# A change to a kernel

A Trainium2 kernel in Tile. Each change is traced through the code before it is run; then its result is given, and at the end why.

## The inputs

From the reference program:

~~~python
D_MODEL = 2048
BATCH = 1
SEQ = 512
DEPTH = 1
HEAD_DIM = 64
Q_BLOCK = 128
RMS_EPS = 1e-6
MASK_VALUE = -1e30
ALIBI_MAX_EXP = 8.0
FOX_HEADS = 7
NSA_HEADS = 8
NSA_KV_GROUPS = 2
NSA_CMP_LEN = 32
NSA_CMP_STRIDE = 16
NSA_SEL_BLOCK = 64
NSA_TOP_N = 16
NSA_WINDOW = 512
NSA_FORCE_SCORE = 1e4
DIL_CONFIGS = ((128, 1), (512, 4), (2048, 16))
DIL_HEADS_PER_GROUP = 3
DIL_HEADS = DIL_HEADS_PER_GROUP * len(DIL_CONFIGS)
DIFF_HEADS = 4
DIFF_QK_DIM = 64
DIFF_V_DIM = 2 * DIFF_QK_DIM
MIX_WIDTH = (FOX_HEADS + NSA_HEADS + DIL_HEADS) * HEAD_DIM + DIFF_HEADS * DIFF_V_DIM
D_FF = ((8 * D_MODEL + 3 * 256 - 1) // (3 * 256)) * 256
NSA_KV = NSA_KV_GROUPS * HEAD_DIM
N_IN = sum(w for _, w in IN_SPLITS)
kernel_name = 'hybrid_parallel_head_decoder'
_drawn_inputs = setup_inputs
def setup_inputs(seed: int = 0) -> dict:
    key = jax.random.key(seed)
    ks = jax.random.split(key, 18)
    D = D_MODEL
    def nrm(k, shape, scale):
        return jax.random.normal(k, shape, jnp.float32) * scale
    return {
        'x': nrm(ks[0], (BATCH, SEQ, D), 1.0),
        'c': nrm(ks[1], (BATCH, D), 1.0),
        'ada_w': nrm(ks[2], (DEPTH, D, 6 * D), 0.5 * D ** -0.5),
        'ada_b': nrm(ks[3], (DEPTH, 6 * D), 0.02),
        'norm_mix_g': 1.0 + nrm(ks[4], (DEPTH, D), 0.02),
        'norm_ffn_g': 1.0 + nrm(ks[5], (DEPTH, D), 0.02),
        'w_in': nrm(ks[6], (DEPTH, D, N_IN), D ** -0.5),
        'fox_f_bias': 3.0 + nrm(ks[7], (DEPTH, FOX_HEADS), 0.5),
        'nsa_cmp_w1': nrm(ks[8], (DEPTH, 2, NSA_CMP_LEN * HEAD_DIM, HEAD_DIM), (NSA_CMP_LEN * HEAD_DIM) ** -0.5),
        'nsa_cmp_w2': nrm(ks[9], (DEPTH, 2, HEAD_DIM, HEAD_DIM), 1.5 * HEAD_DIM ** -0.5),
        'nsa_cmp_pos': nrm(ks[10], (DEPTH, 2, NSA_CMP_LEN, HEAD_DIM), 0.1),
        'diff_lambda': nrm(ks[11], (DEPTH, 4, DIFF_QK_DIM), 0.1),
        'diff_subln_g': 1.0 + nrm(ks[12], (DEPTH, DIFF_V_DIM), 0.02),
        'w_out': nrm(ks[13], (DEPTH, MIX_WIDTH, D), MIX_WIDTH ** -0.5),
        'ffn_w_gate': nrm(ks[14], (DEPTH, D, D_FF), D ** -0.5),
        'ffn_w_up': nrm(ks[15], (DEPTH, D, D_FF), D ** -0.5),
        'ffn_w_down': nrm(ks[16], (DEPTH, D_FF, D), D_FF ** -0.5),
        'final_norm_g': 1.0 + nrm(ks[17], (D,), 0.02),
    }
def setup_inputs(seed=0):
    import zlib
    import numpy as np
    out = dict(_drawn_inputs(seed))
    spreads = {}
    factors = {'norm_mix_g': 8.0,
     'norm_ffn_g': 8.0,
     'fox_f_bias': 3.723,
     'nsa_cmp_pos': 8.0,
     'diff_lambda': 4.813,
     'diff_subln_g': 42.997,
     'final_norm_g': 8.208}
    for name, (base, spread) in spreads.items():
        noise = np.random.default_rng([zlib.crc32(name.encode()), seed]).standard_normal(out[name].shape)
        drawn = base * np.exp(spread * noise) if base else spread * noise
        out[name] = __import__('jax').numpy.asarray(drawn.astype(out[name].dtype))
    for name, factor in factors.items():
        out[name] = (out[name] * factor).astype(out[name].dtype)
    return out
~~~

## The kernel

This version passes the check below. Parts that the changes do not touch are left out, as marked.

~~~python
import math
from collections import deque
from contextlib import ExitStack
import numpy as np
import concourse.bass as bass
import concourse.tile as tile
from concourse import mybir
from concourse._compat import with_exitstack
from concourse.masks import make_identity
F32 = mybir.dt.float32
F32R = mybir.dt.float32r
AF = mybir.ActivationFunctionType
OP = mybir.AluOpType
AX = mybir.AxisListType
S, D, DFF, NIN = 512, 2048, 5632, 5919
KT = D // 128
TB = S // 128
HD = 64
EPS = 1e-6
NEG = -1e30
FOX_Q, FOX_K, FOX_V, FOX_F = 0, 448, 896, 1344
NSA_Q, CMP_K, GATE = 1351, 1863, 2631
DIL_Q, DIL_K, DIL_V = 2655, 3231, 3807
DIFF_Q, DIFF_K, DIFF_V = 4383, 4895, 5407
NSA_SLOPE = [float(np.float32(2.0 ** (-8.0 * h / 8))) for h in range(1, 9)]
DIL_SLOPE = [float(np.float32(2.0 ** (-8.0 * h / 9))) for h in range(1, 10)]
DIFF_SLOPE = [float(np.float32(2.0 ** (-8.0 * h / 4))) for h in range(1, 5)]
LAM_INIT = 0.8 - 0.6 * math.exp(-0.0)
class Stream:
    def __init__(self, nc, pool, raw_bufs, split_bufs):
        self.nc, self.pool = nc, pool
        self.items, self.loaded, self.his, self.los, self.pos = [], 0, 0, 0, 0
        self.rb, self.sb, self.high, self.low = raw_bufs, split_bufs, deque(), deque()
    def add(self, nk, ncol, parts, views=None, patch=None, use=None, keep=False):
        self.items.append(dict(nk=nk, ncol=ncol, parts=parts, views=views, patch=patch, use=use, keep=keep))
    def load(self, n):
        nc = self.nc
        while self.loaded < min(n, len(self.items)):
            it = self.items[self.loaded]
            raw = self.pool.tile([128, 512], F32, name="wraw", tag="wraw", bufs=self.rb)
            for r0, src in it.get("rows", ()):
                nc.sync.dma_start(raw[r0:r0 + 64], src)
            dst = raw[:, 0:it["nk"] * it["ncol"]].rearrange("p (k c) -> p k c", k=it["nk"])
            for c0, w, src in it["parts"]:
                nc.sync.dma_start(dst[:, :, c0:c0 + w], src)
            it["raw"] = raw
            self.loaded += 1
    def split_hi(self, n):
        nc = self.nc
        while self.his < min(n, len(self.items)):
# ... lines 51 to 56 left out
            else:
                it["hi"] = self.pool.tile([128, 512], F32R, name="whi", tag="whi", bufs=self.sb)
# ... lines 59 to 66 left out
    def split_lo(self, n):
        nc = self.nc
        self.split_hi(n)
        while self.los < min(n, len(self.items)):
# ... lines 71 to 77 left out
            else:
                while self.low:
                    self.low.popleft()()
                it["lo"] = self.pool.tile([128, 512], F32R, name="wlo", tag="wlo", bufs=self.sb)
# ... lines 82 to 88 left out
    def get(self):
        while True:
            it = self.items[self.pos]
            self.split_lo(self.pos + 1)
            self.pos += 1
            if not it["use"]:
                return it.pop("hi"), it.pop("lo"), it["nk"], it["ncol"]
    def ahead(self):
        n, p, q = 0, self.pos, self.pos
        while p < len(self.items) and n < self.sb - 2:
            if not self.items[p]["use"]:
                n, q = n + 1, p
            p += 1
        self.split_lo(q)
        self.split_hi(p)
class Pump:
    def __init__(self, width, held, base):
        self.width, self.held, self.base = width, held, base
        self.waiting, self.active, self.chain = deque(), [], deque(maxlen=6)
        self.now, self.credit, self.n, self.ended, self.turned = 0.0, 0.0, 0, {0}, 0.0
    def add(self, prep, steps, after=0, chained=False, wait=0.0, early=0):
        self.n += 1
        u = dict(prep=prep, steps=steps, n=self.n, after=after, chained=chained, wait=wait, done=0, due=0.0)
        self.waiting.insert(max(0, len(self.waiting) - early), u)
        return self.n
    def prepare(self, n):
        for u in list(self.waiting)[0:n]:
            if u["prep"]:
                u["prep"]()
                u["prep"], u["due"] = None, self.now + u["wait"]
# ... lines 119 to 131 left out
    def more(self):
        return any(u["chained"] for u in self.waiting)
# ... lines 134 to 152 left out
    def force(self):
        raise RuntimeError("attention's steps wait for each other")
# ... lines 155 to 167 left out
    def run(self, us, ratio, most=1.5):
        self.now += us
        self.credit = min(self.credit + us * ratio, most)
        while self.credit > 0 and self.step(True):
            pass
    def until(self, n):
        while n not in self.ended and self.step():
            pass
    def drain(self):
        while self.step():
            pass
BASE = 0.5
EARLY = 2
GAP = 1.0
WAIT, DWAIT = 2, 3
CMPW = (4.0, 4.0)
TURN = 1.5
RATIOS = [1.4] * 11
TAIL_RATIO = 1.1
DIRECT = 10
FOX_DIL = [("f0", "f1"), ("f2", "f3"), ("f4", "f5"), ("f6", "d2"), ("d0", "d1"), ("d3", "d4"), ("d6", "d7"), ("d5", "d8")]
def _cols(which, head):
    base = {"qf": FOX_Q, "kf": FOX_K, "vf": FOX_V, "qd": DIL_Q, "kd": DIL_K, "vd": DIL_V}[which + head[0]]
    return (HD, base + HD * int(head[1]))
PROJ = [([("k", 0), ("k", 1), ("k", 2)], [(384, FOX_K)]), ([("v", 0), ("v", 1), ("v", 2)], [(384, FOX_V)])]
# ... lines 193 to 195 left out
EARLY_K = 14
OUT_GROUPS = [(0, 3, 0, EARLY_K), (3, 2, 0, EARLY_K), (0, 3, EARLY_K, KT), (3, 2, EARLY_K, KT), (5, 3, 0, KT), (8, 4, 0, KT),
              (12, 4, 0, KT)]
FFN_CHUNKS = [range(4 * i, min(4 * i + 4, DFF // 256)) for i in range(6)]
FFN_ORDER = []
# ... lines 201 to 206 left out
def block_kernel(ctx: ExitStack, tc: tile.TileContext, a, out):
    nc = tc.nc
    w_in, ada_w, ada_b = a["w_in"], a["ada_w"], a["ada_b"]
    x, c = a["x"], a["c"]
    ctx.enter_context(tc.manual_schedule())
    const = ctx.enter_context(tc.tile_pool(name="const", bufs=1))
    dram = ctx.enter_context(tc.tile_pool(name="dram", bufs=1, space=bass.MemoryType.DRAM))
    psum = ctx.enter_context(tc.tile_pool(name="psum", bufs=1, space=bass.MemoryType.PSUM))
    main = ctx.enter_context(tc.tile_pool(name="main", bufs=1))
    ms = Stream(nc, main, 7, 6)
    before_ffn = ctx.enter_context(ExitStack())
    qk_pool = before_ffn.enter_context(tc.tile_pool(name="qk", bufs=1))
    def bank(tag, bufs=1):
        return psum.tile([128, 512], F32, name="ps_" + tag, tag=tag, bufs=bufs)
    def acc_bank():
        return bank("acc", 3)
    def mm(o, l, r, start, stop):
        nc.tensor.matmul(o, l, r, start=start, stop=stop)
    def mm3(o, lh, ll, rh, rl, first, last):
        mm(o, lh, rh, first, False)
        mm(o, lh, rl, False, False)
        mm(o, ll, rh, False, last)
    def rows(src, r0, nk, c0, ncol, ld):
        return bass.AP(tensor=src.tensor, offset=src.offset + r0 * ld + c0,
                       ap=[[ld, 128], [128 * ld, nk], [1, ncol]])
    ident = const.tile([128, 128], F32, name="ident")
    make_identity(nc, ident)
    ones = const.tile([128, 128], F32, name="ones")
    nc.vector.memset(ones, 1.0)
    esel = const.tile([128, 2], F32, name="esel")
# ... lines 237 to 240 left out
    start_pool = early.enter_context(tc.tile_pool(name="start", bufs=1))
    def uv_tile(pool):
        return pool.tile([128, S], F32, name="uv", tag="uv", bufs=2)
# ... lines 244 to 247 left out
    QK_BUFS = 14
    def qk_tile(dt=F32):
        return qk_pool.tile([128, S], dt, name="qk", tag="qk", bufs=QK_BUFS)
    ADA_BUFS = 6
    def ada_tile():
        return start_pool.tile([128, 4, 256], F32, name="adar", tag="adar", bufs=ADA_BUFS)
# ... lines 254 to 257 left out
    for i in range(2, 16):
        xn.append(qk_tile())
        nc.sync.dma_start(xn[i], x[0, 128 * (i // 4):128 * (i // 4) + 128, 512 * (i % 4):512 * (i % 4) + 512])
    nc.gpsimd.dma_start(vecs[0:96], ada_b.rearrange("l (j p) -> (l j) p", p=128))
    nc.gpsimd.dma_start(vecs[96:112], a["norm_mix_g"].rearrange("l (j p) -> (l j) p", p=128))
    nc.gpsimd.dma_start(vecs[112:128], a["norm_ffn_g"].rearrange("l (j p) -> (l j) p", p=128))
    wf = const.tile([128, KT, 7], F32, name="wf")
    nc.gpsimd.dma_start(wf, rows(w_in, 0, KT, FOX_F, 7, NIN))
    fb = const.tile([128, 7], F32, name="fb")
    nc.gpsimd.dma_start(fb, a["fox_f_bias"][0:1, :].to_broadcast([128, 7]))
    nc.scalar.dma_start(lv, a["diff_lambda"])
    gsub = const.tile([128, 1], F32, name="gsub")
    nc.gpsimd.dma_start(gsub, a["diff_subln_g"].rearrange("l p -> p l"))
    def iota(t, pattern, base, cm):
        nc.gpsimd.iota(t, pattern=pattern, base=base, channel_multiplier=cm,
                       allow_small_or_imprecise_dtypes=True)
    def keep(t, pattern, base, cm, fill):
        nc.gpsimd.affine_select(t, t, pattern=pattern, compare_op=OP.is_ge, fill=fill, base=base,
                                channel_multiplier=cm)
    tri = const.tile([128, 128], F32, name="tri")
    nc.gpsimd.memset(tri, 0.0)
    keep(tri, [[-1, 128]], 0, 1, NEG)
    triu = const.tile([128, 128], F32, name="triu")
    nc.gpsimd.memset(triu, 1.0)
    keep(triu, [[1, 128]], 0, -1, 0.0)
    Tc = const.tile([128, TB, 32], F32, name="Tc")
    iota(Tc, [[-1024, TB], [128, 32]], 248, -8)
    keep(Tc, [[128, TB], [-16, 32]], -31, 1, NEG)
    rv = const.tile([128, TB], F32, name="rv")
    nc.gpsimd.memset(rv, 1.0)
    keep(rv[:, 0:1], [[0, 1]], -31, 1, 0.0)
    ccol = const.tile([128, 16], F32, name="ccol")
    vcol = const.tile([128, 128], F32, name="vcol")
    b1p = const.tile([128, 2, 16], F32, name="b1p")
    A1 = const.tile([128, 16], F32, name="A1")
    H1 = const.tile([128, 16], F32, name="H1")
    G1 = const.tile([128, 16], F32, name="G1")
    A2 = const.tile([128, 16], F32, name="A2")
    H2 = const.tile([128, 16], F32, name="H2")
    ls = const.tile([1, 4], F32, name="ls")
    def columns():
        nc.scalar.activation(ce, cT, AF.Exp, scale=-1.0)
        nc.vector.tensor_scalar(ce, ce, 1.0, None, op0=OP.add)
        nc.vector.reciprocal(ce, ce)
        nc.vector.tensor_tensor(ce, ce, cT, OP.mult)
        nc.vector.tensor_tensor(lm, lv[:, 0:4:2], lv[:, 1:4:2], OP.mult)
        nc.vector.tensor_reduce(ls[:, 0:2], lm, axis=AX.X, op=OP.add)
        nc.scalar.activation(ls[:, 0:2], ls[:, 0:2], AF.Exp)
        nc.scalar.activation(rs1[:, 0:1], ones[:, 0:1], AF.Sqrt)
        nc.vector.tensor_tensor(ls[:, 2:3], ls[:, 1:2], ls[:, 0:1], OP.subtract)
        nc.vector.tensor_scalar(ls[:, 2:3], ls[:, 2:3], -LAM_INIT, None, op0=OP.add)
        nc.vector.tensor_copy(ls[:, 3:4], ls[:, 2:3])
    def columns_turned():
        pb = bank("pt", 2)
        nc.tensor.transpose(pb[:, 0:16], ce, ident[0:16, 0:16])
        nc.vector.tensor_copy(ccol, pb[:, 0:16])
        pb = bank("pt", 2)
        nc.tensor.transpose(pb[:, 0:128], vecs, ident)
        mm(pb[:, 128:130], ones[0:1, :], ls[:, 2:4], True, True)
        nc.vector.tensor_copy(vcol, pb[:, 0:128])
        nc.vector.tensor_copy(nlam, pb[:, 128:129])
    nlam = const.tile([128, 1], F32, name="nlam")
    ada_r = []
    def ada_load():
        n = len(ada_r)
        if n < 64:
            kp, sec, jq = n // 8, 1 - n % 2, (n % 8) // 2
            t = ada_tile()
            nc.sync.dma_start(t, rows(ada_w, 512 * jq, 4, sec * D + 256 * kp, 256, 6 * D))
            ada_r.append(t)
    for _ in range(ADA_BUFS - 1):
        ada_load()
    xT = start_pool.tile([128, KT, S], F32, name="xT")
    xTd = [dram.tile([128, S], F32, name=f"xTd{k}") for k in range(KT)]
    ssq = const.tile([128, TB, 4], F32, name="ssq")
    rs1 = const.tile([128, TB], F32, name="rs1")
    for t in range(TB):
        for g in range(4):
# ... lines 336 to 343 left out
            else:
                nc.vector.tensor_copy(dst, src)
            if g == 0 or g == 2 and t % 2:
                nc.vector.tensor_tensor_reduce(xt, xt, xt, 1.0, 0.0, OP.mult, OP.add, accum_out=ssq[:, t, g:g + 1])
            else:
# ... lines 349 to 353 left out
    def rstd_of(ss, n):
        nc.vector.tensor_scalar(ss, ss, 1.0 / n, EPS, op0=OP.mult, op1=OP.add)
        nc.scalar.activation(ss, ss, AF.Sqrt)
        nc.vector.reciprocal(ss, ss)
    rb = start_pool.tile([128, S], F32, name="rb")
    uh = [None] * KT
    ul = [None] * KT
    def u_tiles(k):
        uh[k] = main.tile([128, S], F32R, name="uh", tag="uh", bufs=KT)
        ul[k] = main.tile([128, S], F32R, name="ul", tag="ul", bufs=KT)
    def u_hi(pool, k, src, rb, A, H):
        u_tiles(k)
        v = uv_tile(pool)
        nc.vector.scalar_tensor_tensor(v, src, A[:, k:k + 1], rb, op0=OP.mult, op1=OP.mult)
        nc.scalar.activation(uh[k], v, AF.Identity, bias=H[:, k:k + 1])
        return lambda: nc.vector.scalar_tensor_tensor(ul[k], v, H[:, k:k + 1], uh[k].bitcast(F32), op0=OP.add,
                                                      op1=OP.subtract)
    def ada_do(kp):
        pb = bank("pv")
        pb2 = bank("sc", 2) if kp == 0 else None
        ac = start_pool.tile([128, 256], F32, name="ac", tag="ac", bufs=1)
        for jq in range(4):
            ws, wh = ada_r[8 * kp + 2 * jq], ada_r[8 * kp + 2 * jq + 1]
            for q in range(4):
                mm(pb[32 * q:32 * q + 32, 0:256], ccol[:, 4 * jq + q:4 * jq + q + 1].to_broadcast([128, 32]),
                   ws[:, q, :], jq == 0, jq == 3)
                if pb2 is not None:
                    mm(pb2[32 * q:32 * q + 32, 0:256], ccol[:, 4 * jq + q:4 * jq + q + 1].to_broadcast([128, 32]),
                       wh[:, q, :], jq == 0, jq == 3)
            ada_load()
# ... lines 384 to 391 left out
        R = start_pool.tile([128, 256], F32, name="R", tag="R", bufs=1)
# ... lines 393 to 406 left out
    mixd = [dram.tile([128, S], F32, name=f"mixd{i}") for i in range(16)]
    cumd = dram.tile([8, S], F32, name="cumd")
    wdd = dram.tile([9, S], F32, name="wdd")
    G2 = {}
    mh, ml = [None] * 16, [None] * 16
    def ada_chunks():
        late = []
        def piece(sec, q, j, box):
            def use(raw):
                if j == 0:
                    box["acc"] = const.tile([128, 512], F32, name="aacc", tag="aacc", bufs=2)
                    nc.vector.tensor_scalar(box["acc"], raw, ccol[:, 0:1], None, op0=OP.mult)
                else:
                    nc.vector.scalar_tensor_tensor(box["acc"], raw, ccol[:, j:j + 1], box["acc"], op0=OP.mult, op1=OP.add)
                if j == 3 and late:
                    late.pop()()
                if j == 15:
                    late.append(lambda: finish(sec, q, box["acc"]))
            return use
        def finish(sec, q, acc):
# ... lines 427 to 442 left out
        for sec in (2, 3, 4, 5):
            for q in range(4):
                box = {}
                for j in range(16):
                    yield lambda sec=sec, q=q, j=j, box=box: ms.add(
                        1, 512, [(0, 512, rows(ada_w, 128 * j, 1, sec * D + 512 * q, 512, 6 * D))],
                        use=piece(sec, q, j, box))
        yield lambda: ms.add(1, 512, [], use=lambda raw: late.pop()())
    spare = [lambda: bank("pt", 2)]
    ada_more = ada_chunks()
    def add_ada(n):
        for _ in range(n):
            f = next(ada_more, None)
            if f:
                f()
    def mix_use(k):
        def use(raw):
            mh[k] = main.tile([128, S], F32R, name="uh", tag="uh", bufs=KT)
            ml[k] = main.tile([128, S], F32R, name="ul", tag="ul", bufs=KT)
            if 7 <= k < 12:
                r = slice(64 if k == 7 else 0, 128)
                nc.vector.tensor_tensor(raw[r], raw[r], mix_w.pop()[r], OP.mult)
            def high():
                nc.scalar.copy(mh[k], raw)
            def low():
                nc.vector.tensor_tensor(ml[k], raw, mh[k].bitcast(F32), OP.subtract)
            if 7 <= k < 12:
                return high, low
            high()
            return None, low
        return use
    mix_w = []
    def mix_items(k):
        if 7 <= k < 12:
            r = (2 * k - 15, 2 * k - 14)
            ms.add(1, 512, [], use=mix_w.append, keep=True)
            ms.items[-1]["rows"] = [(64 * i, wdd[h:h + 1, :].to_broadcast([64, S])) for i, h in enumerate(r) if h >= 0]
        ms.add(1, 512, [(0, 512, mixd[k][:, None, :])], use=mix_use(k), keep=7 <= k < 12)
    def main_items():
        n = 0
        for names, cols in PROJ:
            for k in range(KT):
                c0, ps = 0, []
                for w, c in cols:
                    ps.append((c0, w, rows(w_in, 128 * k, 1, c, w, NIN)))
                    c0 += w
                ms.add(1, 384, ps)
                add_ada(k % 8 < 6)
                while names is PROJ[-1][0] and n < k - 5:
                    mix_items(n)
                    n += 1
        for d0, nd, ka, kb in OUT_GROUPS:
            for k in range(ka, kb):
                ms.add(1, 128 * nd, [(0, 128 * nd, rows(a["w_out"], 128 * k, 1, 128 * d0, 128 * nd, D))])
                while n < min(12, k + 11):
                    mix_items(n)
                    n += 1
                add_ada(d0 != 5 or k > 6)
        for chunk in FFN_ORDER:
            if chunk[0] == "gu":
                for k in range(KT):
                    ms.add(1, 512, [(0, 256, rows(a["ffn_w_gate"], 128 * k, 1, 256 * chunk[1], 256, DFF)),
                                    (256, 256, rows(a["ffn_w_up"], 128 * k, 1, 256 * chunk[1], 256, DFF))])
                    add_ada(chunk[1] > 0)
            else:
                for dc in range(4):
                    for f in chunk[1]:
                        ms.add(1, 512, [(0, 512, rows(a["ffn_w_down"], 128 * f, 1, 512 * dc, 512, D))])
    def f_patch(k):
        def patch(hi, lo):
            if lo is None:
                nc.scalar.copy(hi[:, 280:287], wf[:, k, :])
                return
            nc.vector.tensor_tensor(lo[:, 280:287], wf[:, k, :], hi[:, 280:287].bitcast(F32), OP.subtract)
        return patch
    def start_banks():
        return [acc_bank() for _ in range(3)] + [bank("sc", 2), bank("sc", 2), bank("pt", 2), bank("pt", 2)]
    by_group = [(lambda t: t.rearrange("p (s t c) -> p t s c", s=2, t=4),
                 lambda t: t.rearrange("p (t s c) -> p t s c", s=2, t=4))]
    order = [(1, k) for k in range(8)] + [(2, k) for k in range(8)] + [(1, k) for k in range(8, 16)] + \
            [(2, k) for k in range(8, 16)]
# ... lines 524 to 532 left out
    RING_ORDER = {1: (6, 3, 5, 0, 1, 2, 4), 2: (0, 1, 4, 2, 5, 3, 6)}
# ... lines 534 to 541 left out
    def ada_step():
        while plan and plan[0][0] <= slot[0]:
            next(plan.popleft()[1])
        slot[0] += 1
# ... lines 546 to 551 left out
    dg = uv_tile(start_pool).rearrange("p (t c) -> p t c", t=TB)
    nc.vector.tensor_tensor(dg, ident[:, None, :].to_broadcast([128, TB, 128]),
                            rs1[:, :, None].to_broadcast([128, TB, 128]), OP.mult)
    mm(pb, ones, dg.rearrange("p t c -> p (t c)"), True, True)
    nc.scalar.copy(rb, pb)
# ... lines 557 to 565 left out
    for n, (s, k) in enumerate(order):
# ... lines 567 to 575 left out
        if k == 7:
            part[s] = [None] * 7
            for i in RING_ORDER[s]:
# ... lines 579 to 583 left out
                part[s][i] = p
        if s == 2 and k >= 8:
            for j in (2 * (k - 8), 2 * (k - 8) + 1):
                nc.sync.dma_start(xTd[j], xT[:, j, :])
        if k == 15:
            for i in range(7):
# ... lines 590 to 592 left out
    att = att_stack.enter_context(tc.tile_pool(name="att", bufs=1))
    cmp_k, cmp_v, slc_k, slc_vT, win_k, win_vT, gfT = part[1]
    nsa_q, fox_q = part[2][0:4], part[2][4:7]
    T8 = att.tile([128, 512], F32, name="T8")
    iota(T8, [[8, 512]], -8 * 384, -8)
    keep(T8, [[-1, 512]], 384, 1, NEG)
    T0 = att.tile([128, 256], F32, name="T0")
# ... lines 600 to 602 left out
    T1 = att.tile([128, 128], F32, name="T1")
    iota(T1, [[32, 128]], 0, -32)
    keep(T1, [[-1, 128]], 0, 1, NEG)
    T2 = att.tile([128, 128], F32, name="T2")
# ... lines 607 to 610 left out
    def att_tile(tag, bufs, shape=(128, 512)):
        return att.tile(list(shape), F32, name="at_" + tag, tag=tag, bufs=bufs)
    def v_tile():
        return att_tile("v", 5)
    def b_tile():
        return att_tile("b", 4)
    def stage_tile():
        return att_tile("stage", 2)
    pump = Pump(6, [(0, 2, 2), (2, 3, 2)], BASE)
    def unit(subs, pv, cols, start=True, stop=True, weight=None, extra=None, fin=None, save=()):
# ... lines 621 to 637 left out
        nc.vector.reciprocal(st[:, 6:8], st[:, 4:6])
        if weight is not None:
            nc.vector.tensor_tensor(st[:, 6:8], st[:, 6:8], weight, OP.mult)
        for i, sb in enumerate(subs):
            m = sb["n"]
            nc.vector.tensor_scalar(ps[i][:, 0:m], ps[i][:, 0:m], st[:, 6 + i:7 + i], None, op0=OP.mult)
        for i, h, b in save:
            nc.gpsimd.tensor_copy(dmx[:, h, b:b + 1], st[:, i:i + 1])
            nc.gpsimd.tensor_copy(dzz[:, h, b:b + 1], st[:, 4 + i:5 + i])
        yield 0, 2.4 + 1.7e-3 * n
        pts = []
        for i, sb in enumerate(subs):
# ... lines 650 to 653 left out
            pt = att_tile("pT", 4)
            (nc.vector.tensor_copy if i and m > 128 else nc.scalar.copy)(pt[:, 0:m], pb[:, 0:m])
            pts.append(pt)
        pump.turned = pump.now + TURN + 1e-3 * n
        yield 0.9e-3 * n, 2.0
        if "o" not in pv:
            pv["o"] = bank("pv")
        o = pv["o"]
        for j in range(max(sb["n"] for sb in subs) // 128):
            for i, sb in enumerate(subs):
                h, nb = sb["half"], sb["n"] // 128
                if j < nb:
                    mm(o[64 * h:64 * h + 64, cols], sb["v"](j), pts[i][:, 128 * j:128 * j + 128],
                       start and j == 0, stop and j == nb - 1)
        if extra:
            extra(o)
# ... lines 670 to 672 left out
    def cost_of(n):
        return 0.43 * max(n, 256) / 512 if n > 128 else 0.22
    def plain_score(q, k, s, cols, keys):
        r = slice(64 * s, 64 * s + 64)
        return lambda o: mm(o, q()[r, cols], k()[r, keys], True, True)
    def split_score(d, kk, lo, s, cols, keys):
        def go(o):
            mm(o, d()[s][:, cols], kk()[s][:, keys], True, False)
            mm(o, lo()[s][:, cols], kk()[s][:, keys], False, True)
        return go
    def split_keys(k, kk):
        for s in range(2):
            r, t = slice(64 * s, 64 * s + 64), slice(64 - 64 * s, 128 - 64 * s)
            kk.append(qk_tile(F32R))
            nc.scalar.copy(kk[s][r], k[r])
            nc.vector.tensor_tensor(kk[s][t], k[r], kk[s][r].bitcast(F32), OP.subtract)
            yield 0, GAP
    def twice_queries(q, d):
        for s in range(2):
            d.append(qk_tile(F32R))
            for t in range(2):
                nc.scalar.copy(d[s][64 * t:64 * t + 64], q[64 * s:64 * s + 64])
            yield 0, GAP
    low = [[att.tile([128, S], F32R, name=f"lo{i}{s}") for s in range(2)] for i in range(2)]
    for pair in low:
        for s in range(2):
            nc.gpsimd.memset(pair[s][64 - 64 * s:128 - 64 * s].bitcast(F32), 0.0)
    def low_queries(q, d):
        lo = low.pop(0)
        low.append(lo)
        for s in range(2):
            r = slice(64 * s, 64 * s + 64)
            nc.vector.tensor_tensor(lo[s][r], q[r], d[s][r].bitcast(F32), OP.subtract)
        return lo
    def store_heads(o, heads):
# ... lines 708 to 718 left out
        for h, m, _ in heads:
            nc.gpsimd.dma_start(mixd[m // 2][64 * (m % 2):64 * (m % 2) + 64, :], sg[64 * h:64 * h + 64, :])
    def prep_once(f):
        done = []
        def g():
            if not done:
                done.append(1)
                f()
        return g
    G = att_tile("G", 1, (128, TB, 24))
# ... lines 729 to 772 left out
    def turn(src, dst):
        while pump.now < pump.turned:
            yield 0, pump.turned - pump.now
        pb = bank("pt", 2)
        for j in range(TB):
            nc.tensor.transpose(pb[:, 128 * j:128 * j + 128], src[:, 128 * j:128 * j + 128], ident)
        nc.vector.tensor_copy(dst, pb)
        pump.turned = pump.now + TURN
        yield from ()
        return 0.44, 0
# ... lines 783 to 790 left out
    for s in range(2):
        for hf in range(2):
            nc.sync.dma_start(w1t[s][hf].rearrange("p (j o) -> p j o", o=64),
                                a["nsa_cmp_w1"][0, s, 1024 * hf:1024 * hf + 1024, :].rearrange("(j p) o -> p j o", p=128))
    nc.sync.dma_start(w2t[64:128], a["nsa_cmp_w2"][0, 1])
    for hf in range(2):
        nc.sync.dma_start(w2d[:, 64 * hf:64 * hf + 64], a["nsa_cmp_w2"][0, 0])
    nc.sync.dma_start(cp, a["nsa_cmp_pos"].rearrange("l s (j r) d -> (l s j) (r d)", r=2))
    nc.vector.memset(kcT, 0.0)
    def compress():
# ... lines 801 to 845 left out
    def cmp_attention():
        pcs, sts, sTs = [], [], []
        for g in range(2):
            bt = b_tile().rearrange("p (i a c) -> p i a c", i=TB, a=4)
            for r in range(4):
                nc.gpsimd.tensor_scalar(bt[:, :, r, :], Tc, NSA_SLOPE[4 * g + r], None, op0=OP.mult)
            pb = bank("sc", 2)
            for r in range(4):
# ... lines 854 to 858 left out
        for g in range(2):
# ... lines 860 to 870 left out
            nc.vector.tensor_reduce(m, p3, axis=AX.X, op=OP.max)
            nc.vector.tensor_tensor(p3, p3, m[:, :, None].to_broadcast([128, 16, 32]), OP.subtract)
            nc.scalar.activation(p, p, AF.Exp, scale=0.125)
            pcs.append(p)
            sts.append(m)
            yield 0.44, CMPW[0]
        for g in range(2):
# ... lines 878 to 881 left out
            z4 = z.rearrange("p (i a) -> p i a", i=TB)
            nc.vector.tensor_tensor(z4, z4, rv[:, :, None].to_broadcast([128, TB, 4]), OP.mult)
            nc.vector.tensor_tensor(z4, z4, G[:, :, 12 * g:12 * g + 12:3], OP.mult)
            nc.vector.tensor_tensor(p3, p3, z[:, :, None].to_broadcast([128, 16, 32]), OP.mult)
            yield 0, CMPW[1]
        for g in range(2):
# ... lines 888 to 898 left out
    compressed = pump.add(None, compress())
    kks, ds, los = {}, {}, {}
    def split_nsa_keys():
        for b, k in enumerate((slc_k, win_k)):
            kks[b] = []
            yield from split_keys(k, kks[b])
        ds[0] = []
        yield from twice_queries(nsa_q[0], ds[0])
        return 0, 0
    pump.add(None, split_nsa_keys(), compressed)
    cmp_end = pump.add(None, cmp_attention(), compressed)
    def split_nsa_queries(t):
        while t == 0 and len(ds.get(t, ())) < 2:
            yield 0, GAP
        if t not in ds:
            ds[t] = []
            yield from twice_queries(nsa_q[t], ds[t])
        los[t] = low_queries(nsa_q[t], ds[t])
        yield 0, 1.5
        return 0, 0
    def alibi(slopes, T):
        tiles = []
        def prep():
            for sl in slopes:
                t = b_tile()
                n = T.shape[-1]
                nc.gpsimd.tensor_scalar(t[:, 0:n], T, sl, None, op0=OP.mult)
                tiles.append(t)
        return tiles, prep_once(prep)
    def nsa_pair(t):
# ... lines 929 to 931 left out
        for i in range(TB):
            for b, (kT, v) in enumerate(((slc_k, slc_v), (win_k, win_v))):
                n = 128 * (i + 1)
                cols = slice(128 * i, 128 * i + 128)
                subs = [dict(score=split_score(lambda: ds[t], lambda b=b: kks[b], lambda: los[t], s, cols, slice(0, n)),
                             n=n, half=s, cost=cost_of(n),
                             bias=lambda s=s, i=i: tiles[s][:, 384 - 128 * i:512],
                             v=lambda j, s=s, v=v: v[:, 128 * j + 64 * s:128 * j + 64 * s + 64]) for s in range(2)]
                def extra(o, t=t, cols=cols):
                    for s in range(2):
                        mm(o[64 * s:64 * s + 64, cols], vc4[32 * t:32 * t + 32, s, :], pTc[32 * t:32 * t + 32, s, cols],
                           False, True)
                last = b == 1 and i == TB - 1
                pump.add(prep, unit(subs, pv, cols, start=b == 0, stop=False,
                                    weight=G[:, i, 3 * t + 1 + b:3 * t + 14 + b:12], extra=extra if b else None,
                                    fin=(lambda o, t=t: store_heads(o, [(0, 7 + t, 0), (1, 11 + t, 0)])) if last else None), split, True, 1.5)
    for t in range(4):
        nsa_pair(t)
    nsa_end = pump.n
    pd = {(w, p): dram.tile([128, S], F32, name=f"pd_{w}{p}") for w in "qkv" for p in range(8 + DIRECT - 7)}
    PERM = (None, 4, 16)
    def order_of(p, half):
        if p >= 8 or FOX_DIL[p][half][0] == "f":
            return 0
        return int(FOX_DIL[p][half][1]) // 3
    def permuted(eng, dst, src, g):
        if g == 0:
            eng(dst, src)
        else:
            eng(dst.rearrange("p (r m) -> p r m", r=PERM[g]), src.rearrange("p (m r) -> p r m", r=PERM[g]))
    def keep_tile(key, pb):
        t = att_tile("kt", 3)
        g = [order_of(key[1], s) for s in range(2)]
        if g[0] == g[1]:
            permuted(nc.scalar.copy, t, pb, g[0])
        else:
            for s in range(2):
                r = slice(64 * s, 64 * s + 64)
                permuted(nc.scalar.copy, t[r], pb[r], g[s])
        nc.gpsimd.dma_start(pd[key], t)
    dmx = att_tile("dmx", 1, (128, 9, TB))
    dzz = att_tile("dzz", 1, (128, 9, TB))
    def fetch(p, box):
        def prep():
            for w in "vkq":
                box[w] = qk_tile()
                nc.gpsimd.dma_start(box[w], pd[w, p])
        return prep_once(prep)
    def turn_box(box, split, first=None, wait=5.0, last=WAIT):
        if first:
            first()
            yield 0, wait
        box["vn"] = v_tile()
        yield from turn(box["v"], box["vn"])
        yield 0.44, GAP
        if split:
            box["d"], box["kk"] = [], []
            yield from twice_queries(box["q"], box["d"])
            yield from split_keys(box["k"], box["kk"])
            box["lo"] = low_queries(box["q"], box["d"])
            yield 0, last
        return 0, 0
    def score_of(box, split, s, cols, keys):
        if split:
            return split_score(lambda: box["d"], lambda: box["kk"], lambda: box["lo"], s, cols, keys)
        return plain_score(lambda: box["q"], lambda: box["k"], s, cols, keys)
    def add_pair(p):
        box, pv = {}, {}
        split = p < 5
        turned = pump.add(fetch(p, box) if p else None, turn_box(box, split, None if p else fetch(p, box)), wait=5.0,
                          early=EARLY if p else 0)
        heads = [(h[0], int(h[1])) for h in FOX_DIL[p]]
        C = [None, None]
        for i in range(TB):
            cols = slice(128 * i, 128 * i + 128)
            subs, bs, save = [], [None, None], []
            def prep(i=i, bs=bs):
                for s, (kind, h) in enumerate(heads):
                    if kind == "f":
                        if C[s] is None:
                            C[s] = att_tile("c", 2)
                            nc.sync.dma_start(C[s], cumd[h:h + 1, :].to_broadcast([128, S]))
                        n = 128 * (i + 1)
                        t = b_tile()
                        nc.gpsimd.tensor_scalar(t[:, 0:n], C[s][:, 0:n], cq8[:, i, h:h + 1], None, op0=OP.add)
                        nc.gpsimd.tensor_tensor(t[:, n - 128:n], t[:, n - 128:n], tri, OP.add)
                        bs[s] = t
                    else:
                        if C[s] is None:
                            T = (T0, T1, T2)[h // 3]
                            C[s] = b_tile()
                            nc.gpsimd.tensor_scalar(C[s][:, 0:T.shape[-1]], T, DIL_SLOPE[h], None, op0=OP.mult)
                        bs[s] = C[s]
            for s, (kind, h) in enumerate(heads):
                if kind == "f":
                    k0, c0 = 0, 0
                elif h < 3:
                    k0 = max(0, i - 1)
                    c0 = 128 * (1 - (i - k0))
                else:
                    k0, c0 = i, 0
                n = 128 * (i + 1 - k0)
                subs.append(dict(score=score_of(box, split, s, cols, slice(128 * k0, 128 * (i + 1))), n=n, half=s,
                                 cost=cost_of(n),
                                 bias=lambda s=s, bs=bs, c0=c0, n=n: bs[s][:, c0:c0 + n],
                                 v=lambda j, s=s, k0=k0: box["vn"][:, 128 * (k0 + j) + 64 * s:128 * (k0 + j) + 64 * s + 64]))
                if kind == "d":
                    save.append((s, h, i))
            fin = None
            if i == TB - 1:
                fin = lambda o: store_heads(o, [(s, h if k == "f" else 15 + h, order_of(p, s))
                                                for s, (k, h) in enumerate(heads)])
            pump.add(prep_once(prep), unit(subs, pv, cols, fin=fin, save=save), turned, True, 2.0)
        return pump.n
    def dil_weights():
        def turned(src, g):
            pb = bank("pt", 2)
            for b in range(TB):
                nc.tensor.transpose(pb[0:3, 128 * b:128 * b + 128], src[:, 3 * g:3 * g + 3, b], ident)
            if g == 0:
                return pb[0:3], lambda t: t[0:3]
            r = (None, 4, 16)[g]
            return pb[0:3].rearrange("p (r m) -> p r m", r=r), lambda t: t[0:3].rearrange("p (m r) -> p r m", r=r)
        rm = []
        for g in range(3):
# ... lines 1057 to 1075 left out
        for g in range(3):
            nc.vector.tensor_tensor(rm[g][0:3], rm[g][0:3], top[0:3], OP.mult)
            nc.gpsimd.dma_start(wdd[3 * g:3 * g + 3, :], rm[g][0:3])
        return 0, 0
    projected, mraw = [], {}
    def diff_units(h, box):
        tiles, prep = alibi([DIFF_SLOPE[h]], T8)
        pv = {}
        if box:
            turned = pump.add(None, turn_box(box, True, lambda: None, 1.5, DWAIT), early=EARLY)
        else:
            turned = pump.add(fetch(8 + h, box), turn_box(box, True, last=DWAIT), wait=7.0, early=EARLY)
        def one(i):
# ... lines 1089 to 1116 left out
            yield 0.9e-3 * n, 2.0
            if "o" not in pv:
                pv["o"] = bank("pv")
            o = pv["o"]
# ... lines 1121 to 1126 left out
        def norm():
# ... lines 1128 to 1145 left out
            else:
                nc.gpsimd.dma_start(mixd[12 + h], sg)
            return 0.44, 0
        for i in range(TB):
            last = pump.add(prep, one(i), turned, True, 1.5)
        return pump.add(None, norm(), last)
    def weights_still(bk, rh, rl, ntile, done, ratio, want=None, ks=(0, KT)):
        for k in range(*ks):
            if want:
                want(k)
            hi, lo, _, _ = ms.get()
            for n in range(ntile):
                b = slice(128 * n, 128 * n + 128)
                mm3(bk[n], hi[:, b], lo[:, b], rh[k], rl[k], k == 0, k == KT - 1)
                if n == 0:
                    ms.ahead()
                if k == KT - 1:
                    done(n, bk[n])
                pump.run(0.65, ratio, 3.0 if k == KT - 1 else 1.5)
    def data_still(bk, lh, ll, ks, done, by_tile):
        def one(t, n, hi, lo):
            b = slice(128 * t, 128 * t + 128)
            mm3(bk[t], lh[ks[n]][:, b], ll[ks[n]][:, b], hi, lo, n == 0, n == len(ks) - 1)
            if t == 0 and not by_tile:
                ms.ahead()
            if n == len(ks) - 1:
                done(t, bk[t])
        if by_tile:
            ws = [ms.get()[0:2] for _ in ks]
# ... lines 1175 to 1182 left out
    for p in range(3):
        nc.sync.dma_start(pd["q", p], fox_q[p])
    diff_end = [0] * 4
    def attend(g):
        if g == 1:
            for p in range(3):
                add_pair(p)
        elif 2 <= g < 7:
            add_pair(g + 1)
            if g == 6:
                dilw.append(pump.add(None, dil_weights(), pump.n))
        elif 7 <= g < DIRECT:
            diff_end[g - 7] = diff_units(g - 7, {})
    def keep_diff(box, w, pb):
        box[w] = att_tile("kt", 3)
        nc.scalar.copy(box[w], pb)
    dilw = []
    for g, (keys, _) in enumerate(PROJ):
        box = {}
        weights_still([acc_bank() for _ in range(3)], uh, ul, 3,
                      lambda n, pb: keep_diff(box, keys[n][0], pb) if g >= DIRECT else keep_tile(keys[n], pb), RATIOS[g],
                      want=lambda k: attend(g - 1) if k == 5 else None)
        if g >= DIRECT:
            diff_end[g - 7] = diff_units(g - 7, box)
# ... lines 1207 to 1209 left out
    def mix_late(step):
        for i in range(4):
            if i not in mraw and (i < 2 or mraw.get(i - 2) == 0):
                if step >= (8 + i if i < 2 else 2 * EARLY_K):
                    pump.until(diff_end[i])
                if diff_end[i] and diff_end[i] in pump.ended:
                    t = att_tile("c", 2)
                    nc.gpsimd.dma_start(t, mixd[12 + i])
                    mraw[i] = (t, step)
            if mraw.get(i) and step >= min(mraw[i][1] + 3, 2 * EARLY_K):
                mix_use(12 + i)(mraw[i][0])[1]()
                mraw[i] = 0
    held = [acc_bank() for _ in range(3)]
    weights_still(held, mh, ml, 3, None, TAIL_RATIO, want=mix_late, ks=(0, EARLY_K))
    while pump.more():
        pump.step()
    held += [bank("sc", 2), bank("sc", 2)]
    weights_still(held[3:5], mh, ml, 2, None, TAIL_RATIO, want=lambda k: mix_late(EARLY_K + k), ks=(0, EARLY_K))
    while mraw.get(3) != 0:
        mix_late(2 * EARLY_K)
    pump.drain()
    before_ffn.close()
    ffn = ctx.enter_context(tc.tile_pool(name="ffn", bufs=1))
    nat = ffn.tile([128, TB, D], F32, name="nat")
    g2b = ffn.tile([128, D], F32, name="g2b")
    G2["g2"] = g2b
    ht_stack = ExitStack()
    htp = ht_stack.enter_context(tc.tile_pool(name="ht", bufs=1))
    rb2 = htp.tile([128, S], F32, name="rb2")
    sacc = htp.tile([128, S], F32, name="sacc")
    hT = [htp.tile([128, S], F32, name=f"hT{d}") for d in range(KT)]
    for d in range(KT):
        nc.gpsimd.dma_start(hT[d], xTd[d])
    nc.gpsimd.dma_start(g2b, ada_b[0:1, 5 * D:6 * D].to_broadcast([128, D]))
    turn_no = [0]
    def next_four():
        turn_no[0] += 1
        if turn_no[0] % 2:
            spare[0] = acc_bank
            return [bank("sc", 2), bank("sc", 2), bank("pt", 2), bank("pt", 2)]
        spare[0] = lambda: bank("sc", 2)
        return [acc_bank(), acc_bank(), acc_bank(), bank("pv")]
    def out_done(d0):
        def done(n, pb):
            d = d0 + n
            nc.vector.scalar_tensor_tensor(hT[d], pb, G1[:, d:d + 1], hT[d], op0=OP.mult, op1=OP.add)
            if sqs:
                sq = sqs.pop()
                nc.vector.tensor_tensor(sacc, sacc, sq, OP.add)
            if d == 0:
                nc.scalar.activation(sacc, hT[d], AF.Square)
                return
            sqs.append(ffn.tile([128, S], F32, name="tmp", tag="tmp", bufs=4))
            nc.scalar.activation(sqs[0], hT[d], AF.Square)
            if d == KT - 1:
                nc.scalar.activation(rb2[:, 0:1], ones[:, 0:1], AF.Sqrt)
        return done
    sqs = []
    def natural(t, g):
        pb = spare[0]()
        for j in range(4):
            nc.tensor.transpose(pb[:, 128 * j:128 * j + 128], hT[4 * g + j][:, 128 * t:128 * t + 128], ident)
        nc.scalar.copy(nat[:, t, 512 * g:512 * g + 512], pb)
        yield from ()
        return 0.44, 0
    def first_out(k):
        if k == 4:
            for n in range(5):
                out_done(0)(n, held[n])
    for bk, part in ((held[0:3], OUT_GROUPS[2]), (held[3:5], OUT_GROUPS[3])):
        weights_still(bk, mh, ml, len(bk), lambda n, pb: None, 0, ks=part[2:4])
    turned = 0
    for d0, nd, _, _ in OUT_GROUPS[4:]:
        if d0 == 5:
            spare[0] = lambda: bank("sc", 2)
            bk = [bank("pt", 2), bank("pt", 2), bank("pv")]
        else:
            bk = next_four()
        weights_still(bk, mh, ml, nd, out_done(d0), 0.4, want=first_out if d0 == 5 else None)
        pump.drain()
        while 4 * turned + 4 <= d0 + nd < KT:
            for t in range(TB):
                pump.add(None, natural(t, turned))
            turned += 1
    turn_no[0] = 0
    rs2 = htp.tile([128, TB], F32, name="rs2")
    dg2 = uv_tile(htp).rearrange("p (t c) -> p t c", t=TB)
    pb = bank("pt", 2)
    for t in range(TB):
        b = slice(128 * t, 128 * t + 128)
        mm(pb[:, 2 * t:2 * t + 2], sacc[:, b], ones[:, 0:2], True, False)
        mm(pb[:, 2 * t:2 * t + 2], sqs[0][:, b], ones[:, 0:2], False, True)
    nc.vector.tensor_copy(rs2, pb[:, 0:2 * TB:2])
    rstd_of(rs2, D)
    nc.vector.tensor_tensor(dg2, ident[:, None, :].to_broadcast([128, TB, 128]),
                            rs2[:, :, None].to_broadcast([128, TB, 128]), OP.mult)
    spare[0] = acc_bank
    for t in range(TB):
        pump.add(None, natural(t, turned))
    pump.step()
    pump.step()
    pbr = bank("pt", 2)
    mm(pbr, ones, dg2.rearrange("p t c -> p (t c)"), True, True)
    second = {0: u_hi(htp, 0, hT[0], pbr, A2, H2)}
    nc.scalar.copy(rb2, pbr)
    second[0]()
    second[1] = u_hi(htp, 1, hT[1], rb2, A2, H2)
    pump.drain()
    def u_next(k):
        if k + 2 < KT:
            second[k + 2] = u_hi(htp, k + 2, hT[k + 2], rb2, A2, H2)
        if k + 1 < KT:
            second[k + 1]()
    hid = {}
    hid_pool = [None]
    def gu_done(p, bk):
        def done(n, pb):
            if n < 2:
                return
            i = n - 2
            s = ffn.tile([128, S], F32, name="tmp", tag="tmp", bufs=4)
            nc.scalar.activation(s, bk[i], AF.Silu)
            nc.vector.tensor_tensor(s, s, pb, OP.mult)
            h = hid_pool[0].tile([128, S], F32R, name="hh", tag="hh", bufs=10)
            l = hid_pool[0].tile([128, S], F32R, name="hl", tag="hl", bufs=10)
            nc.scalar.copy(h, s)
            nc.vector.tensor_tensor(l, s, h.bitcast(F32), OP.subtract)
            hid[2 * p + i] = (h, l)
        return done
    gfb = []
    fss = ffn.tile([128, TB, 4], F32, name="fss")
    frs = ffn.tile([128, TB], F32, name="frs")
    def final_root(t):
        r = frs[:, t:t + 1]
        nc.vector.tensor_reduce(r, fss[:, t, :], axis=AX.X, op=OP.add)
        nc.vector.tensor_scalar(r, r, 1.0 / D, EPS, op0=OP.mult, op1=OP.add)
        nc.scalar.activation(r, r, AF.Sqrt)
    def final_out(t):
        r = frs[:, t:t + 1]
        nc.vector.reciprocal(r, r)
        for q in (1, 0):
            c2 = slice(1024 * q, 1024 * q + 1024)
            if q:
                nc.vector.tensor_scalar(nat[:, t, c2], nat[:, t, c2], r, None, op0=OP.mult)
            else:
                nc.scalar.activation(nat[:, t, c2], nat[:, t, c2], AF.Copy, scale=r)
            (nc.sync if q or t < TB - 1 else nc.scalar).dma_start(out[0, 128 * t:128 * t + 128, c2], nat[:, t, c2])
    def down_done(dc, last):
        def done(t, pb):
            cs = slice(512 * dc, 512 * dc + 512)
            if last and dc == 3 and t:
                final_root(t - 1)
            s = ffn.tile([128, S], F32, name="tmp", tag="tmp", bufs=4)
            nc.vector.tensor_tensor(s, pb, g2b[:, cs], OP.mult)
            nc.vector.tensor_tensor(nat[:, t, cs], nat[:, t, cs], s, OP.add)
            if last:
                j = ffn.tile([128, S], F32, name="tmp", tag="tmp", bufs=4)
                nc.scalar.activation(j, nat[:, t, cs], AF.Square, accum_out=fss[:, t, dc:dc + 1])
                nc.gpsimd.tensor_tensor(nat[:, t, cs], nat[:, t, cs], gfb[dc], OP.mult)
                if dc == 3:
                    if t:
# ... lines 1371 to 1375 left out
    for step in FFN_ORDER:
        if step[0] == "gu":
            bk = next_four()
            done = gu_done(step[1], bk)
            if hid_pool[0] is None:
                kept = []
                weights_still(bk, uh, ul, 4, lambda n, pb: kept.append((n, pb)), 0, want=u_next)
                ht_stack.close()
                hid_pool[0] = ctx.enter_context(tc.tile_pool(name="hid", bufs=1))
                for n, pb in kept:
                    done(n, pb)
            else:
                weights_still(bk, uh, ul, 4, done, 0)
        else:
            hh = {f: hid[f][0] for f in step[1]}
            hl = {f: hid[f][1] for f in step[1]}
            if step[2]:
                for dc in range(4):
                    gfb.append(main.tile([128, S], F32, name="gfb", tag="uh", bufs=KT))
                    nc.gpsimd.dma_start(gfb[dc], a["final_norm_g"].rearrange("(o d) -> o d", o=1)
                                        [:, 512 * dc:512 * dc + 512].to_broadcast([128, S]))
                nc.scalar.activation(frs[:, 0:1], ones[:, 0:1], AF.Sqrt)
            for dc in range(4):
                data_still(next_four(), hh, hl, step[1], down_done(dc, step[2]), step[2] and dc == 3)
_INS = ['x', 'c', 'ada_w', 'ada_b', 'norm_mix_g', 'norm_ffn_g', 'w_in', 'fox_f_bias', 'nsa_cmp_w1', 'nsa_cmp_w2',
        'nsa_cmp_pos', 'diff_lambda', 'diff_subln_g', 'w_out', 'ffn_w_gate', 'ffn_w_up', 'ffn_w_down', 'final_norm_g']
def kernel(**inputs):
# ... lines 1403 to 1406 left out
    for name in _INS:
        v = np.ascontiguousarray(inputs[name])
        arrays[f"in_{name}_dram"] = v
        aps[name] = nc.dram_tensor(f"in_{name}_dram", v.shape, mybir.dt.from_np(v.dtype), kind="ExternalInput").ap()
    out = nc.dram_tensor("out_0_dram", (1, S, D), F32, kind="ExternalOutput").ap()
# ... lines 1412 to 1416 left out
~~~

## The check

Each version is built for the chip and then run in the instruction-level simulator with its race detector on. The run must end, and the outputs must be finite and agree with the reference within bounds. A version can fail by a data race, a semaphore race, a deadlock, NaN or inf, wrong values, a read of memory that it has not written, or a refusal by the build. The simulator fills memory that was never written with NaN and refuses most reads of bytes that still belong to an earlier tile. Tile gives a tile its slot at its first write; tiles of one tag take their slots in the order in which the code first writes them, while other ready work may be reordered; a deadlock over slots is found when the kernel is built.

## Change 1, to the kernel above

~~~diff
--- before.py
+++ after.py
@@ -487,7 +487,7 @@
                     ps.append((c0, w, rows(w_in, 128 * k, 1, c, w, NIN)))
                     c0 += w
                 ms.add(1, 384, ps)
-                add_ada(k % 8 < 6)
+                add_ada(names is not PROJ[-1][0] and k % 8 < 7)
                 while names is PROJ[-1][0] and n < k - 5:
                     mix_items(n)
                     n += 1
@@ -1010,7 +1010,7 @@
                     if kind == "f":
                         if C[s] is None:
                             C[s] = att_tile("c", 2)
-                            nc.sync.dma_start(C[s], cumd[h:h + 1, :].to_broadcast([128, S]))
+                            nc.scalar.dma_start(C[s], cumd[h:h + 1, :].to_broadcast([128, S]))
                         n = 128 * (i + 1)
                         t = b_tile()
                         nc.gpsimd.tensor_scalar(t[:, 0:n], C[s][:, 0:n], cq8[:, i, h:h + 1], None, op0=OP.add)
@@ -1238,9 +1238,10 @@
     rb2 = htp.tile([128, S], F32, name="rb2")
     sacc = htp.tile([128, S], F32, name="sacc")
     hT = [htp.tile([128, S], F32, name=f"hT{d}") for d in range(KT)]
-    for d in range(KT):
-        nc.gpsimd.dma_start(hT[d], xTd[d])
-    nc.gpsimd.dma_start(g2b, ada_b[0:1, 5 * D:6 * D].to_broadcast([128, D]))
+    def load_hT(ds):
+        for d in ds:
+            nc.gpsimd.dma_start(hT[d], xTd[d])
+    load_hT(range(5))
     turn_no = [0]
     def next_four():
         turn_no[0] += 1
@@ -1272,8 +1273,12 @@
         nc.scalar.copy(nat[:, t, 512 * g:512 * g + 512], pb)
         yield from ()
         return 0.44, 0
-    def first_out(k):
-        if k == 4:
+    def before_out(d0, nd, k):
+        if k == 2:
+            load_hT(range(d0, d0 + nd))
+            if d0 == 8:
+                nc.gpsimd.dma_start(g2b, ada_b[0:1, 5 * D:6 * D].to_broadcast([128, D]))
+        if k == 4 and d0 == 5:
             for n in range(5):
                 out_done(0)(n, held[n])
     for bk, part in ((held[0:3], OUT_GROUPS[2]), (held[3:5], OUT_GROUPS[3])):
@@ -1285,7 +1290,7 @@
             bk = [bank("pt", 2), bank("pt", 2), bank("pv")]
         else:
             bk = next_four()
-        weights_still(bk, mh, ml, nd, out_done(d0), 0.4, want=first_out if d0 == 5 else None)
+        weights_still(bk, mh, ml, nd, out_done(d0), 0.4, want=lambda k: before_out(d0, nd, k))
         pump.drain()
         while 4 * turned + 4 <= d0 + nd < KT:
             for t in range(TB):
~~~

### Trace

1. The diff, hunk by hunk.
 - `add_ada(k % 8 < 6)` becomes `add_ada(names is not PROJ[-1][0] and k % 8 < 7)`. It moves the ada chunk items in the `ms` stream (tag "wraw", 7 slots) and so moves the `finish` calls and their `spare[0]()` banks.
 - The broadcast of `cumd` into `C[s]` (tag "c", 2 slots) moves from the sync queue to the scalar queue.
 - The sixteen `hT[d]` loads become `load_hT(range(5))`. The `g2b` load leaves this place.
 - `first_out` becomes `before_out(d0, nd, k)`, which loads hT d0..d0+nd-1 at k == 2, loads g2b at k == 2 of d0 == 8, and runs the five held `out_done` calls at k == 4 of d0 == 5.
 - `want` is now a lambda for all three late groups.

2. Number of ada items. `ada_chunks` yields 4 sections x 4 quarters x 16 = 256 items plus one last pop, 257 in all. `attend` covers g - 7 for g up to 9, `DIRECT` = 10 adds g = 10, `diff_end` has four places and `RATIOS` has 11, so PROJ has groups 0..10. Before: 11 x 12 = 132. After: 10 x 14 = 140, since `False and ...` makes `range(False)` empty. OUT_GROUPS adds 14 + 14 + 2 + 2 + 9 + 16 + 16 = 73. Totals before the FFN are 205 and 213. The remaining 44 come from "gu" chunks with index above 0, 16 each, three chunks. All 257 are still consumed, and by the same chunk as before.

3. Are the early sections ready? Section 2 (items 0..63) finishes at item 67, in PROJ; section 4 ends with item 191 and finishes at the j == 3 of the next, item 195. New positions: the d0 == 5 group starts at 140 + 32 = 172 and holds 172..180, group 8 holds 181..196, group 12 holds 197..212. Item 195 lies in group 8, ahead of the A2 and H2 reads after the loop. They are finished sooner than before.

4. Does a moved `finish` ask for a bank that is held? Finishes occur at indices with remainder 3 modulo 16.
 - Items 147 and 163 fall in OUT groups 0 and 1, where `spare` is still "pt", while "acc" and "sc" are held.
 - Item 179 is new inside d0 == 5, where `spare` is "sc" and `held[3:5]` has both sc banks until k == 4. Items there exist only for k > 6, so 179 belongs to k = 14. `ahead` goes up to `sb - 2` = 4 ordinary items. At k = 3 it reaches weights 4..7 and stops before the ada item behind 7; at k = 4 it takes that first ada item, and `want(4)` has already been called before `ms.get()`. So 179 is used near k = 11, after the five `out_done` reads that free the sc banks. The suspected slot cycle does not form.
 - Item 195 in group 8 uses "acc": `held[0:3]` was read at k == 4 of the previous group, and group 8 itself has sc and pt.
 - Item 211 in group 12 uses "sc", freed by group 8's `done` calls; group 12 has acc x3 and pv.

5. Section 5 and g2b. `finish` for section 5 is left out, but `G2["g2"] = g2b` shows that it works on this tile. Its first call is item 211, previously in the FFN, now in group 12 (k = 14, taken near k = 11). The g2b load is written at k == 2 of group 8, a whole group earlier. An add to g2b therefore follows the load in program order and Tile orders the accesses. The other section 5 finishes (227, 243, 256) fall in FFN chunks 1 to 3. Had the load been in group 12's end, 211 would have read unwritten bytes; it is not.

6. hT, who writes before the first read.
 - Tiles 0..4: loaded before the loop, read by `out_done(0)` at k == 4 of d0 == 5.
 - d0 = 5, nd = 3: tiles 5, 6, 7 loaded at k == 2, read at k == 15.
 - d0 = 8, nd = 4: 8..11. d0 = 12, nd = 4: 12..15. The union is 0..15 with no gap or repeat.
 - `natural(t, 0)` and `(t, 1)` are queued after d0 + nd = 8, so need 0..7; turn 2 after 12 needs 8..11; turn 3 comes after the loop. Each is loaded.
 - The lambda reads d0 and nd of the running iteration because `weights_still` calls it immediately. `ks` defaults to (0, KT), so k == 2 and k == 4 both occur.
 - hT tags differ by name, one slot each. `nat`, `rb2` and `sacc` are untouched. The DRAM sources xTd were written in the early phase and are never rewritten in printed lines.

7. GpSimd queue. The later DMAs sit there among little else in this phase; for data, the hT loads wait for xTd, and each load waits for the old bytes of the closed pools. The Trainium skill on DMA says only a completion semaphore orders dependent DMAs; Tile draws those from the tiles hT, xTd and g2b. Nothing relied on the old single block of loads as a barrier.

8. `nc.scalar.dma_start(C[s], ...)`. A plain fp32 broadcast copy is legal from ACT by the Trainium skill's page on DMA, being neither a cast nor an accumulate. Can it block the scalar queue for ever? For pair 1 (f2, f3) the tag "c" slots are those of pair 0, last read by `prep(0, 3)` on GpSimd. That prep writes b tiles into slots of `prep(0, 1)` (4 slots, two per prep), freed by the bias reads of unit (0, 1). The cycle needs those reads to depend on a scalar instruction written after this DMA. `prepare` handles the first n waiting units. Prep (1, 0) is reached when unit (0, 3) or (0, 2) heads the list if n is 2 or 3, so (0, 1) has already left the waiting list. The calling n and the first part of `unit` are left out, so this closes only that far. The printed lines show no cycle; a temporary stall of ACT is all that follows from them.

9. Data for the same DMA: cumd is a DRAM tile from `dram`, so its writes are tracked whichever queue reads it. The readers of C[s], GpSimd `tensor_scalar`, get a semaphore from Tile; the queue change does not remove it.

10. Raw slots in the stream. In the last PROJ group the later `mix_items` keep raws (`keep=True`); the ada items there vanish, so pressure on the 7 slots falls. Elsewhere 14 of 16 weights instead of 12 are followed by one use item, and `aacc` (2 slots) still sees finish at j == 3 after the next j == 0, so at most two accumulators live.

11. Weighing. The riskiest accesses are the scalar DMA behind the "c" slots and the section 5 finish on g2b. The second closes with `if d0 == 8` at k == 2; the first closes on the printed order, with some doubt from lines left out. The sc bank at item 179 closes with `d0 != 5 or k > 6`. The forecast is that the version passes, with a residual chance of a deadlock through the scalar queue.

Verdict before the run: it passes the check (chance of passing: 83 in 100).

### Result

The version passed the check. It also gave the right result on a Trainium2 chip.

## Why change 1 passed

A near version read memory that it had not written, or went out of bounds:

~~~text
RuntimeError: Attempt to read data for sbuf tensor g2b_10081 (id: 1902) accessed memory that's potentially conflicting with
  - lo00_2162 (line 696, id: 407)
~~~

From that version to this one:

~~~diff
--- before.py
+++ after.py
@@ -1277,4 +1277,6 @@
         if k == 2:
             load_hT(range(d0, d0 + nd))
+            if d0 == 8:
+                nc.gpsimd.dma_start(g2b, ada_b[0:1, 5 * D:6 * D].to_broadcast([128, D]))
         if k == 4 and d0 == 5:
             for n in range(5):
@@ -1324,5 +1326,4 @@
         if k + 1 < KT:
             second[k + 1]()
-    nc.gpsimd.dma_start(g2b, ada_b[0:1, 5 * D:6 * D].to_broadcast([128, D]))
     hid = {}
     hid_pool = [None]
~~~

The place that could most easily have broken is the first read of `g2b`. The `add_ada` hunk raises the ada items added before the FFN from 132 + 73 = 205 to 140 + 73 = 213. Section 5's first quarter is items 192 to 207; `if j == 3 and late` runs its `finish` at item 211. Before, 211 fell in an FFN chunk. Now it belongs to k = 14 of the d0 = 12 group (items 197 to 212), and `ahead` takes it near k = 11.

The deciding rule comes from the code's order: `g2b` must be loaded before that `finish`. The line that keeps it is the `g2b` DMA under `if d0 == 8`, at k == 2, a group ahead.

The near version lacks that line and loads `g2b` after `u_next`, behind the whole d0 = 12 group. Its message reports a read of `g2b` meeting `lo00`, an attention tile whose bytes the new `ffn` pool reuses: nothing had written `g2b` yet. The reader is likely section 5's `finish`, since the message does not name the instruction and that body is left out; `G2["g2"] = g2b` supports it. In the kernel before this change the load stood directly after the `hT` loads, after the first two of `OUT_GROUPS` and ahead of the other five.

The trace in hindsight. The forecast was right. Step 5 decided it: item 211 now lies in group 12, and the load at k == 2 of group 8 precedes it.

Step 2 is false in "by the same chunk as before": 257 − 205 = 52 items filled three chunks of 16 and put 4 in a fourth; 257 − 213 = 44 end in the third. Step 4 is false in "Finishes occur at indices with remainder 3 modulo 16": the last is item 256, remainder 0, as step 5 itself lists. It is also inexact in having "sc" held at item 147: in OUT group 0 `held` has only the three "acc" banks, and it takes the two "sc" banks after that group.

Step 8 rested on left-out lines of `unit` and on an unseen `prepare` count; the result settles that the scalar-queue DMA made no deadlock. The 11 PROJ groups were inferred from `attend`, `DIRECT`, `diff_end` and `RATIOS`, and the body of `finish` was not printed.

To carry over. When a change adds more items to a shared stream, recount which loop each item's callback now runs in, and check that every tile it reads is loaded earlier in program order than that point.
